# A change to a kernel

A Trainium2 kernel in raw Bass. Each change is traced through the code before it is run; then its result is given, and at the end why.

## The inputs

From the reference program:

~~~python
D_MODEL = 2048
BATCH = 1
SEQ = 256
DEPTH = 1
D_MIX = D_MODEL
D_LRU = D_MIX // 2
D_RET = D_MIX - D_LRU
LRU_BLOCKS = 8
LRU_BLOCK_W = D_LRU // LRU_BLOCKS
CONV_W = 4
LRU_C = 8.0
RET_HEADS = 8
RET_HD = D_RET // RET_HEADS
CHUNK = 128
ROPE_BASE = 10000.0
D_FF = ((8 * D_MODEL + 3 * 256 - 1) // (3 * 256)) * 256
EPS = 1e-6
SPLITS = (D_LRU, 2 * D_LRU, 2 * D_LRU + D_RET, 2 * D_LRU + 2 * D_RET, 2 * D_LRU + 3 * D_RET)
D_IN = 2 * D_LRU + 4 * D_RET
GRID_W = 64
CTX_LEN = 256
D_SGU = D_MODEL // 4
SGU_HEADS = 4
SGU_HD = D_SGU // SGU_HEADS
SGU_CHUNK = 128
D_MLSTM = D_MODEL // 2
MLSTM_HEADS = 4
MLSTM_HD = D_MLSTM // MLSTM_HEADS
MLSTM_CHUNK = 128
QK_CONV = 3
D_POOL = D_MODEL // 4
POOL_WINDOWS = (2, 4, 8, 16)
POOL_GC = D_POOL // len(POOL_WINDOWS)
N_GATES = 2 * 2 * MLSTM_HEADS
OFF_U = 0
OFF_V = OFF_U + D_SGU
OFF_P = OFF_V + D_SGU
OFF_Q = OFF_P + D_POOL
OFF_O = OFF_Q + D_MLSTM
OFF_K = OFF_O + D_MLSTM
OFF_VM = OFF_K + D_MLSTM
OFF_G = OFF_VM + D_MLSTM
def setup_inputs(seed=0):
    out = dict(first_inputs(seed))
    for name, value in second_inputs(seed + 1).items():
        if name != "x":
            out[name + "_2"] = value
    return out
def setup_inputs(seed=0):
    import zlib
    import numpy as np
    out = dict(_drawn_inputs(seed))
    spreads = {}
    factors = {'ln1_w': 2.794,
     'conv_b': 3.105,
     'gate_a_b': 64.0,
     'gate_x_b': 55.733,
     'ret_gn_w': 6.287,
     'ln2_w': 3.99,
     'final_norm_w': 2.784,
     'ctx_2': 4.078,
     'c_ctx_2': 4.571,
     'ada_b_2': 2.953,
     'norm_mix_2': 4.089,
     'norm_ffn_2': 18.908,
     'sgu_norm_2': 8.0,
     'sgu_b_2': 4.675,
     'mlstm_norm_2': 42.419,
     'pool_scale_2': 3.384,
     'qk_conv_2': 3.285}
    for name, (base, spread) in spreads.items():
        noise = np.random.default_rng([zlib.crc32(name.encode()), seed]).standard_normal(out[name].shape)
        drawn = base * np.exp(spread * noise) if base else spread * noise
        out[name] = __import__('jax').numpy.asarray(drawn.astype(out[name].dtype))
    for name, factor in factors.items():
        out[name] = (out[name] * factor).astype(out[name].dtype)
    return out
~~~

## The kernel

This version passes the check below. Parts that the changes do not touch are left out, as marked.

~~~python
from contextlib import ExitStack
import numpy as np
import concourse.bass as bass
from concourse import mybir
ALU = mybir.AluOpType
ACT = mybir.ActivationFunctionType
AX = mybir.AxisListType
F32 = mybir.dt.float32
F32R = mybir.dt.float32r
U32 = mybir.dt.uint32
I32 = mybir.dt.int32
P = 128
NB = 2
T = NB * P
D = 2048
KT = D // P
EPS = 1e-6
# ... lines 18 to 25 stand in the diff
LRU_C = 8.0
HEADS = 8
W_IN_TILES = 6144 // CW
D_FF = 5632
FT = D_FF // CW
# ... lines 31 to 34 left out
GRID_W = 64
MH = 4
MD = 256
# ... lines 38 to 42 left out
CTX_TILES = 2 * D_ML // CW
# ... lines 44 to 47 left out
TOPK = 16
SLOTS = PH * TOPK
GATH = 8
# ... lines 51 to 62 stand in the diff
NCH = S_WQ + OUT_TILES * CPT
Q_IN = 0
Q_OUT = Q_IN + W_IN_TILES
Q_FFN = Q_OUT + OUT_TILES
Q_CTX = Q_FFN + 2 * FT
Q_IN2 = Q_CTX + CTX_TILES
Q_OUT2 = Q_IN2 + W2_TILES
Q_WQ = Q_OUT2 + OUT_TILES
# ... lines 71 to 79 left out
def lin(const, i=None, step=0):
    return const if i is None else i * step + const
def build(nc, a, out, until=99):
    with ExitStack() as ctx:
        sems = {}
        def sem(name):
            if name not in sems:
                sems[name] = ctx.enter_context(nc.semaphore(name))
            return sems[name]
        class Chain:
            def __init__(self, eng, name):
                self.eng, self.sem, self.n = eng, sem(name), 0
            def mark(self, ins):
                self.n += 1
                ins.then_inc(self.sem, 1)
            def sync(self):
                self.eng.wait_ge(self.sem, self.n)
            def __call__(self, ins):
                self.mark(ins)
# ... lines 99 to 105 stand in the diff
        arena = ctx.enter_context(nc.sbuf_tensor("arena", [P, words], F32))
        arena_at = nc.lookup_mloc(arena).addr
        def view(name, where, off, shape, dt=F32):
            return nc.alloc_sbuf_tensor_at(name, [P] + shape, dt, offset=arena_at + 4 * (region[where] + off))
        ident = view("ident", "ident", 0, [P])
        cols = view("cols", "cols", 0, [512])
        modt = view("modt", "modt", 0, [6 * KT, 2])
# ... lines 113 to 121 stand in the diff
        ALLB = DB + bank[0:4]
        small_at = [0]
        def tiny(name, shape, dt=F32):
# ... lines 125 to 129 left out
        def col(name, j=0, n=1, rows=P):
            o, w = COL[name]
            assert j + n <= w
            return cols[0:rows, o + j:o + j + n]
# ... lines 134 to 137 left out
        sc_mix = tiny("sc_mix", [2, KT])
        sc_ffn = tiny("sc_ffn", [KT])
        csil = tiny("csil", [KT, 2])
        lam_t = [tiny(f"lam_t{i}", [LB]) for i in range(5)]
# ... lines 142 to 154 stand in the diff
        rope = view("rope", "C", C1["rope"], [NB, 2, P // 2])
        lru_x = view("lru_x", "TMP", 0, [LB, T + CONV_W - 1])
        lru_b = view("lru_b", "TMP", 0, [LB, T])
        lru_u = view("lru_u", "TMP", LB * (T + CONV_W - 1), [LB, T])
        lru_g = view("lru_g", "TMP", LB * (2 * T + CONV_W - 1), [LB, T])
        rt = [view(f"rt{i}", "TMP", 1024 * i, [KT, P // 2]) for i in range(4)]
# ... lines 161 to 164 left out
        ret_sq = view("ret_sq", "TMP", 0, [NB, HEADS, P])
        FH = view("FH", "P", 0, [CK, T], F32R)
        FL = view("FL", "P", 1024, [CK, T], F32R)
# ... lines 168 to 173 stand in the diff
            return Pin[:, :, 1024 * j:1024 * (j + 1)]
        pool_t = view("pool_t", "C", C2["pool"], [len(PW), NB, T])
        sgu_w = view("sgu_w", "C", C2["sguw"], [SH, P])
# ... lines 177 to 179 left out
        wg = view("wg", "MISC", 776, [KT, NG])
        ctx_x = view("ctx_x", "P", 0, [NB, D])
# ... lines 182 to 270 left out
        @block.sync
        def _(sp):
            sp.dma_start(cols[:, 0:NCOL], a["cols"]).then_inc(sem("cols_landed"), 16)
# ... lines 274 to 289 stand in the diff
            sp.dma_start(out.rearrange("o (b p) d -> p (o b) d", p=P), X[:, :, :]).then_inc(sem("out_stored"), 16)
            sp.wait_ge(sem("out_stored"), 16)
        @block.gpsimd
        def _(pool):
# ... lines 294 to 316 left out
            for table, g0, b in (("u_tab", 0, 0), ("u_tab", SLOTS, 1), ("v_tab", 2 * SLOTS, 0), ("v_tab", 3 * SLOTS, 1)):
                if g0 < 2 * SLOTS:
                    pool.wait_ge(sem("idx_ready"), b + 1)
                with pool.Fori(0, SLOTS // GSTEP) as i:
                    for s in range(GSTEP):
                        if s % GATH == 0:
                            pool.tensor_copy(step_idx[:, s // GATH, :], idx[:, b, bass.ds(lin(s, i, GSTEP), GATH)]).then_inc(
                                sem("step_idx_ready"), 1)
                            pool.wait_ge(sem("step_idx_ready"), lin(g0 // GATH + s // GATH + 1, i, GSTEP // GATH))
                        pool.wait_ge(sem("row_used"), lin(g0 + s + 1, i, GSTEP))
                        pool.sem_inc(sem("gathers"), 1)
                        pool.indirect_dma_start(
                            out=rows_g[:, s % GATH, :], out_offset=None, in_=a[table],
                            in_offset=bass.IndirectOffsetOnAxis(ap=step_idx[:, s // GATH, s % GATH:s % GATH + 1], axis=0),
                        ).then_inc(sem(f"row_landed{s % GATH}"), 16)
        @block.tensor
# ... lines 333 to 339 stand in the diff
                        t = slice(b * P, (b + 1) * P)
                        o = banks[b][:, :]
                        pe.matmul(o, ah[:, k0 + k, t], wh[:, w], start=first and k == 0, stop=False)
                        mm = pe.matmul(o, ah[:, k0 + k, t], wl[:, w], start=False,
                                       stop=al is None and last and k == nk - 1)
                        if al is not None:
                            mm = pe.matmul(o, al[:, k0 + k, t], wh[:, w], start=False, stop=last and k == nk - 1)
                mm.then_inc(split_used, 1)
            def tile(n, q, par, i=None, per=0, qper=0):
                pe.wait_ge(acc_free_act, lin(q + 1, i, qper))
                pe.wait_ge(acc_free_dve, lin(q + 1, i, qper))
                for m in range(CPT):
                    products(n + m, ACC[par], m * CK, CK, i, per, UH, UL, first=m == 0, last=m == CPT - 1)
# ... lines 353 to 364 left out
                    mm.then_inc(sem(name), 1)
            def norm_turned(rows, call, xn):
                pe.wait_ge(sem("xn_ready"), NB * (rows + 1))
# ... lines 368 to 388 stand in the diff
            if until < 2:
                return
            pe.wait_ge(acc_free_act, Q_OUT + 2)
            pe.wait_ge(acc_free_dve, Q_OUT + 2)
# ... lines 393 to 436 left out
            pe.wait_ge(sem("y1_ready"), 2 * LB)
            linear(S_OUT, Q_OUT, OUT_TILES)
            if until < 3:
# ... lines 440 to 450 stand in the diff
                    for m in range(4):
# ... lines 452 to 469 stand in the diff
                g = DB[2]
                for b in range(NB):
                    for k in range(KT):
                        for part in (UH, UL):
                            mm = pe.matmul(g[:, b * NG:(b + 1) * NG], part[:, k, span(b)].bitcast(F32), wg[:, k, :],
                                           start=part is UH and k == 0, stop=part is UL and k == KT - 1)
# ... lines 476 to 492 left out
            def columns(S):
                pe.wait_ge(sem("rows_ready"), S.s + 1)
                kinds = [S.A, S.wk, S.lf, S.ex] if S.lat else [None, S.wk]
                for kind, row in enumerate(kinds):
                    for d in range(2):
                        for n in range(NB):
                            o = ((kind * 2 + d) * NB + n) * MH
                            if row is not None:
                                pe.matmul(DB[2][:, o:o + MH], row[:, d, span(n)], ident[0:MH, 0:MH], start=True, stop=True)
                for d in range(2):
                    for n in range(NB):
                        o = ((4 * 2 + d) * NB + n) * MH
                        mm = pe.matmul(DB[2][:, o:o + MH], dcy[0:MH, d, n:n + 1].to_broadcast([MH, P]), ident[0:MH, 0:MH],
                                       start=True, stop=True)
                mm.then_inc(sem("cols_ps"), 1)
# ... lines 508 to 517 left out
            pe.wait_ge(sem("down_added"), 2 + FT * OUT_TILES)
# ... lines 519 to 581 left out
            for step, d, n in L.steps:
# ... lines 583 to 588 left out
                for h in range(MH):
# ... lines 590 to 599 left out
                    pe.matmul(ACC[h % 2][0][:, 0:VA], wb[:, h % 2, :], L.v1[:, n, h, :], start=True, stop=True).then_inc(
# ... lines 601 to 616 left out
            pe.wait_ge(sem("y2_ready"), KT)
# ... lines 618 to 629 left out
            pe.wait_ge(acc_free_act, Q_WQ + OUT_TILES + 2)
            pe.wait_ge(acc_free_dve, Q_WQ + OUT_TILES + 2)
# ... lines 632 to 640 left out
        @block.scalar
        def _(act):
            chain = Chain(act, "act_chain")
# ... lines 644 to 656 stand in the diff
                pairs = tiles // 2
                last = n0 + tiles * CPT == NCH
                with act.Fori(0, pairs - last) as i:
                    for par in range(2):
                        tile(n0 + CPT * par, lambda: evacuate((q0 + par) % 2, lin(par, i, 2)), i, 2 * CPT)
                for t in range(2 * (pairs - last), tiles):
                    tile(n0 + CPT * t, lambda: evacuate((q0 + t) % 2, t))
            def to(dst, width):
                def evacuate(par, t):
                    act.activation(dst(t), ACC[par][0][:, 0:width], ACT.Copy).then_inc(acc_free_act, 1)
                return evacuate
            def nothing(par, t):
                act.sem_inc(acc_free_act, 1)
# ... lines 670 to 672 left out
            def norm_turned(rows, call, scale, bias=None):
                root(rows)
                for j in range(8):
                    act.wait_ge(sem("xn_turned"), 8 * call + j + 1)
                    for m in range(2):
                        k = 2 * j + m
                        src = ALLB[j][:, m * T:(m + 1) * T]
                        if bias is None:
                            ins = act.activation(UH[:, k, :], src, ACT.Copy, scale=scale(k))
                        else:
                            ins = act.activation(UH[:, k, :], src, ACT.Identity, scale=scale(k), bias=bias(k))
                        ins.then_inc(sem("uh_ready"), 1)
            act.wait_ge(sem("cols_landed"), 16)
# ... lines 686 to 705 stand in the diff
                return
            for j in range(4):
                act.wait_ge(sem("lru_x_turned"), j + 1)
                act.activation(lru_x[:, 2 * j:2 * j + 2, CONV_W - 1:],
                               DB[j][:, :].rearrange("p (b t) -> p b t", t=T), ACT.Copy).then_inc(sem("lru_x_ready"), 1)
# ... lines 711 to 716 left out
            for name, dst, banks, w in (("ba", rg, DB, 0), ("bx", ig, bank[0:4], LB)):
                for b in range(LB):
                    act.wait_ge(sem("lru_gate_ps"), w + b // 2 * 2 + 2)
                    act.activation(dst(b), banks[b // 2][:, (b % 2) * T:(b % 2 + 1) * T], ACT.Sigmoid,
                                   bias=col(name, b)).then_inc(sem("lru_gates_ready"), 1)
# ... lines 722 to 730 left out
            act.activation(UH[:, 0:LB, :], lru_g[:, :, :], ACT.Copy).then_inc(sem("lru_yh_ready"), 1)
            for j in range(8):
                act.wait_ge(sem("qk_turned"), j + 1)
                qk = half(j // 4)
                for m in range(2):
                    ins = act.activation(qk(2 * (j % 4) + m), (DB if j < 4 else bank[0:4])[j % 4][:, m * T:(m + 1) * T],
                                         ACT.Copy)
                ins.then_inc(sem("qk_ready"), 1)
            act.wait_ge(sem("ret_kv"), 1)
            for j in range(2):
                act.activation(ret_r[:, 4 * j:4 * j + 4, :], DB[j][:, :].rearrange("p (h e) -> p h e", e=P),
                               ACT.Copy).then_inc(sem("ret_r_ready"), 1)
            act.activation(Pin[:, :, C_G:C_G + 1024], Pin[:, :, C_G:C_G + 1024], ACT.Silu).then_inc(sem("ret_gate"), 1)
            act.wait_ge(sem("gn_var"), 1)
            act.activation(gn[1][:, :], gn[0][:, :], ACT.Sqrt).then_inc(sem("gn_root"), 1)
            for j in range(4):
                act.wait_ge(sem("ret_turned"), j + 1)
                for m in range(2):
                    h = 2 * j + m
                    act.activation(UH[:, LB + h, :], bank[j][:, m * T:(m + 1) * T], ACT.Copy,
                                   scale=col("gnw", h)).then_inc(sem("ret_yh_ready"), 1)
# ... lines 752 to 784 stand in the diff
            def pads(name, base, banks, pad, done):
                for j in range(4):
                    act.wait_ge(sem(name), base + j + 1)
                    act.activation(pad[:, 2 * j:2 * j + 2, 1:T + 1], banks[j][:, :].rearrange("p (b t) -> p b t", t=T),
                                   ACT.Copy).then_inc(sem(done), 1)
            def keys_turned(S):
# ... lines 791 to 795 left out
                for b in range(MB):
                    ins = act.activation(S.kT(b), S.kT(b), ACT.Copy, scale=float(MD) ** -0.5)
                ins.then_inc(sem("k_silu"), 1)
                if S.lat:
                    act.wait_ge(sem("v1_ready"), 1)
                for j in range(4):
                    act.wait_ge(sem("k_back"), 4 * S.s + j + 1)
                    act.activation(S.k_tok(j // 2, (j % 2) * CW, CW), bank[j][:, :], ACT.Copy).then_inc(sem("k_tok_ready"), 1)
            def gate_rows(S):
# ... lines 805 to 819 left out
                act.sem_inc(sem("rows_exp"), 1)
# ... lines 821 to 832 left out
            act.wait_ge(acc_free_dve, Q_OUT2 + 2)
            act.activation(P2[:, :, O_U:O_P], P2[:, :, O_U:O_P], ACT.Gelu_apprx_tanh).then_inc(sem("sgu_gelu"), 1)
            for g in range(len(PW)):
                act.wait_ge(sem("pool_ps"), g // 2 * 2 + 2)
                act.activation(pool_d[:, g, :], DB[g // 2][:, (g % 2) * T:(g % 2 + 1) * T], ACT.Copy).then_inc(
# ... lines 838 to 853 left out
            for b in range(MB):
                ins = act.activation(qT(b), qT(b), ACT.Silu)
# ... lines 856 to 880 left out
            for j in range(4):
                act.wait_ge(sem("ml_turned"), j + 1)
                for m in range(2):
                    b = 2 * j + m
                    act.activation(UH[:, 4 + b, :], DB[j][:, m * T:(m + 1) * T], ACT.Copy, scale=col("mlnorm", b)).then_inc(
# ... lines 886 to 888 left out
            def spread(q, dst):
                for j in range(4):
                    act.wait_ge(sem("spread_ps"), 4 * q + j + 1)
                    act.activation(dst[:, j * CW:(j + 1) * CW], DB[j][:, :], ACT.Copy).then_inc(sem("spread_ready"), 1)
# ... lines 893 to 896 left out
            act.wait_ge(sem("u_ready"), KT * 5)
# ... lines 898 to 901 left out
            for j in range(8):
                act.wait_ge(sem("pq_turned"), j + 1)
                act.activation(q_t[:, 2 * j:2 * j + 2, :], ALLB[j][:, :].rearrange("p (b t) -> p b t", t=T),
                               ACT.Copy).then_inc(sem("q_t_ready"), 1)
            for j in range(8):
                act.wait_ge(sem("key_ps"), j + 1)
                act.activation(key_s[:, j // 4, 4 * (j % 4):4 * (j % 4) + 4, :],
                               ALLB[j][:, :].rearrange("p (b t) -> p b t", t=NKEY), ACT.Copy).then_inc(sem("key_s_ready"), 1)
# ... lines 910 to 921 left out
        def _(dve):
            link = Chain(dve, "dve_chain")
            def lo(n, i=None, per=0):
# ... lines 925 to 935 stand in the diff
                pairs = tiles // 2
                last = n0 + tiles * CPT == NCH
                with dve.Fori(0, pairs - last) as i:
                    for par in range(2):
                        tile(n0 + CPT * par, lambda: evacuate((q0 + par) % 2, lin(par, i, 2)), i, 2 * CPT)
                for t in range(2 * (pairs - last), tiles):
                    tile(n0 + CPT * t, lambda: evacuate((q0 + t) % 2, t))
            def to(dst, width):
                def evacuate(par, t):
                    dve.tensor_copy(dst(t), ACC[par][1][:, 0:width]).then_inc(acc_free_dve, 1)
                return evacuate
            def add_to_x(par, t):
                for b in range(NB):
                    x = X[:, b, bass.ds(t * CW, CW)]
                    ins = dve.tensor_tensor(x, ACC[par][b][:, :], x, ALU.add)
                ins.then_inc(acc_free_dve, 1)
            def norm_rows(call, x, xn):
# ... lines 953 to 955 left out
                dve.tensor_scalar(ms[:, :], ss[:, :], 1.0 / D, EPS, ALU.mult, ALU.add).then_inc(sem("ms_ready"), 1)
# ... lines 957 to 961 left out
            def norm_turned(rows, call, x, xn, scale, bias=None):
                norm_rows(rows, x, xn)
                for k in range(KT):
                    src = ALLB[k // 2][:, (k % 2) * T:(k % 2 + 1) * T]
                    dve.wait_ge(sem("uh_ready"), KT * call + k // 2 * 2 + 2)
                    if bias is None:
                        ins = dve.scalar_tensor_tensor(UL[:, k, :], src, scale(k), UH[:, k, :].bitcast(F32), ALU.mult,
                                                       ALU.subtract)
                    else:
# ... lines 971 to 981 stand in the diff
            dve.scalar_tensor_tensor(lam_t[0][:, :], col("lam", 0, LB), -1.0, col("lam", 0, LB), ALU.mult, ALU.max).then_inc(sem("lam_abs"), 1)
            dve.wait_ge(sem("lam_exp"), 1)
            link(dve.tensor_scalar(s[:, :], z[:, :], 2.0, None, ALU.add))
# ... lines 985 to 991 left out
            link(dve.tensor_tensor(acc[:, :], acc[:, :], s[:, :], ALU.mult))
            link(dve.tensor_scalar(e[:, :], col("lam", 0, LB), -1.0, 0.0, ALU.mult, ALU.max))
# ... lines 994 to 1018 stand in the diff
            if until < 2:
                return
# ... lines 1021 to 1031 left out
            dve.sem_inc(sem("lru_u_ready"), 1)
# ... lines 1033 to 1048 left out
            dve.tensor_tensor(UL[:, 0:LB, :], lru_g[:, :, :], UH[:, 0:LB, :].bitcast(F32), ALU.subtract).then_inc(
# ... lines 1050 to 1052 left out
            dve.wait_ge(acc_free_act, Q_OUT + 2)
            dve.wait_ge(acc_free_dve, Q_OUT + 2)
            for b in range(NB):
# ... lines 1056 to 1063 left out
                dve.sem_inc(sem("rope_ready"), 1)
# ... lines 1065 to 1069 left out
            for j in range(4):
                dve.wait_ge(sem("ret_scores"), j + 1)
                for m in range(2):
                    h = 2 * j + m
                    ins = dve.tensor_tensor(ret_s[:, h, :, :], DB[j][:, m * T:(m + 1) * T].rearrange("p (n q) -> p n q", q=P),
                                            decay[:, h:h + 1, :].to_broadcast([P, NB, P]), ALU.mult)
                ins.then_inc(sem("ret_s_ready"), 1)
# ... lines 1077 to 1102 left out
            for h in range(HEADS):
                dve.wait_ge(sem("ret_yh_ready"), h // 2 * 2 + 2)
                dve.scalar_tensor_tensor(UL[:, LB + h, :], bank[h // 2][:, (h % 2) * T:(h % 2 + 1) * T], col("gnw", h),
                                         UH[:, LB + h, :].bitcast(F32), ALU.mult, ALU.subtract).then_inc(
                    sem("y1_ready"), 1)
            linear(S_OUT, Q_OUT, OUT_TILES, add_to_x)
# ... lines 1109 to 1114 stand in the diff
                dve.wait_ge(acc_free_act, lin(Q_FFN + 2 + 2 * (nth + 1), i, 2))
                if i is not None:
                    dve.wait_ge(sem("ff_turned"), lin(nth, i, 1))
                for b in range(NB):
                    ins = dve.tensor_tensor(ff[:, b, :], ACC[1][b][:, :], ff_g[:, b, :], ALU.mult)
                ins.then_inc(sem("ff_ready"), 1)
                dve.sem_inc(acc_free_dve, 2)
            def turned(i=None, nth=0):
                for k in range(CK):
                    dve.wait_ge(sem("ffh_ready"), lin(CK * nth + k // 2 * 2 + 2, i, CK))
                    dve.tensor_tensor(FL[:, k, :], bank[2 + k // 2][:, (k % 2) * T:(k % 2 + 1) * T],
                                      FH[:, k, :].bitcast(F32), ALU.subtract).then_inc(sem("ffT_ready"), 1)
            def add_down(n, j, i=None, per=0):
                dve.wait_ge(split_used, lin(n + 1, i, per))
                for b in range(NB):
# ... lines 1130 to 1155 stand in the diff
            norm_rows(2, X, XN)
            dve.wait_ge(sem("xn_ready"), 2 * 3)
            dve.wait_ge(sem("fnw_landed"), 16)
            for b in range(NB):
                link.mark(dve.tensor_tensor(X[:, b, :], XN[:, b, :], fnw[:, :], ALU.mult))
            link.sync()
            dve.sem_inc(sem("x2_ready"), 1)
# ... lines 1163 to 1181 left out
            def gate_rows(S):
# ... lines 1183 to 1198 left out
                for step, d, n in S.steps:
# ... lines 1200 to 1202 left out
                    last = last_of(S.M, d, n)
# ... lines 1204 to 1208 left out
                dve.sem_inc(sem("row_max"), 1)
# ... lines 1210 to 1212 left out
                dve.sem_inc(sem("rows_ready"), 1)
            def columns(S):
                dve.wait_ge(sem("cols_ps"), S.s + 1)
                for k in range(5) if S.lat else (1, 4):
                    w = 2 * NB * MH
                    link.mark(dve.tensor_copy(co[:, k, :, :, :].rearrange("p d n h -> p (d n h)"), DB[2][:, k * w:(k + 1) * w]))
                link.sync()
                dve.sem_inc(sem("co_ready"), 1)
# ... lines 1221 to 1282 left out
            for b in range(NB):
                v = P2[:, b, O_V:O_P]
                ins = dve.scalar_tensor_tensor(v, v, rinv[:, b:b + 1], sgu_n[:, :], ALU.mult, ALU.mult)
            ins.then_inc(sem("sgu_v_ready"), 1)
            dve.wait_ge(sem("sgu_ps"), 1)
            for n in range(NB):
                for h in range(SH):
                    u = P2[:, n, O_U + h * P:O_U + (h + 1) * P]
                    ins = dve.scalar_tensor_tensor(u, DB[n][:, h * P:(h + 1) * P], col("sgub", h), u, ALU.add, ALU.mult)
# ... lines 1292 to 1316 left out
            for step, d, n in L.steps:
# ... lines 1318 to 1321 left out
                for h in range(MH):
# ... lines 1323 to 1331 left out
                    if step == 0:
                        ins = dve.tensor_scalar(y, t[:, 0:MD], den[:, 1:2], None, ALU.mult)
                    else:
                        ins = dve.scalar_tensor_tensor(y, t[:, 0:MD], den[:, 1:2], y, ALU.mult, ALU.add)
# ... lines 1336 to 1362 left out
            def add_gated(par, t):
                for b in range(NB):
                    ins = dve.tensor_tensor(g_tmp[:, b, :], ACC[par][b][:, :], gb1[:, bass.ds(t * CW, CW)], ALU.mult)
                ins.then_inc(sem("gated"), 1)
                dve.wait_ge(sem("gated"), t + 1)
                for b in range(NB):
                    x = X[:, b, bass.ds(t * CW, CW)]
                    ins = dve.tensor_tensor(x, g_tmp[:, b, :], x, ALU.add)
# ... lines 1371 to 1447 left out
            for b in range(NB):
# ... lines 1449 to 1464 left out
                dve.tensor_scalar(ms[:, b:b + 1], ss[:, b:b + 1], 1.0 / D, EPS, ALU.mult, ALU.add).then_inc(sem("fin_ms"), 1)
# ... lines 1466 to 1470 left out
def tables():
# ... lines 1472 to 1482 left out
    rows = T // GRID_W
    pool = np.zeros((P, len(PW), NB, T))
    for g, w in enumerate(PW):
        def box(n):
            i = np.arange(n)
            lo, hi = np.clip(i - w // 2, 0, n), np.clip(i - w // 2 + w, 0, n)
# ... lines 1489 to 1493 left out
    sel = np.zeros((P, 2))
    sel[[0, 2], 0] = sel[[1, 3], 1] = 1.0
# ... lines 1496 to 1498 left out
def chunks(w, rows_first=False):
    k, n = w.shape
    c = w.reshape(k // (CK * P), CK, P, n // CW, CW)
    c = c.transpose(0, 3, 2, 1, 4) if rows_first else c.transpose(3, 0, 2, 1, 4)
    return c.reshape(c.shape[0], c.shape[1], P, CK * CW)
def layout(v):
    t = tables()
    one = {n: np.asarray(x) for n, x in v.items()}
    first = {n: x[0] for n, x in one.items() if n not in ("x", "final_norm_w", "c_ctx_2", "ctx_2", "c_2", "norm_final_2")}
    stream = np.empty((NCH, P, CK * CW), np.float32)
    def put(at, c):
# ... lines 1510 to 1524 stand in the diff
    put(S_WQ, chunks(first["peer_wq_2"]))
    def down_cols(x):
        return np.ascontiguousarray(x.reshape(-1, P).T)
    parts = {"ln1": down_cols(first["ln1_w"]), "ln2": down_cols(first["ln2_w"]), "ba": down_cols(first["gate_a_b"]),
             "bx": down_cols(first["gate_x_b"]), "conv": down_cols(first["conv_w"]), "convb": down_cols(first["conv_b"]),
             "lam": down_cols(first["lru_lambda"]), "gnw": down_cols(first["ret_gn_w"]), "nmix": down_cols(first["norm_mix_2"]),
             "nffn": down_cols(first["norm_ffn_2"]), "ada_b": down_cols(first["ada_b_2"]),
# ... lines 1532 to 1562 left out
~~~

## The check

Each version is built for the chip and then run in the instruction-level simulator with its race detector on. The run must end, and the outputs must be finite and agree with the reference within bounds. A version can fail by a data race, a semaphore race, a deadlock, NaN or inf, wrong values, a read of memory that it has not written, or a refusal by the build. The simulator fills memory that was never written with NaN and refuses most reads of bytes that still belong to an earlier tile.

## Change 1, to the kernel above

~~~diff
--- before.py
+++ after.py
@@ -18,8 +18,8 @@
 CW = 512
 CK = 4
 CPT = KT // CK
-RAW = 4
-SPLIT = 2
+SLOTS_W = 4
+LEAD = 2
 D_LRU = 1024
 LB = D_LRU // P
 CONV_W = 4
@@ -51,12 +51,17 @@
 GSTEP = 2 * GATH
 LOWEST = -3.0e38
 ADA_TILES = 6 * D // CW
+ADA_STEP = 2
 OUT_TILES = D // CW
-S_ADA = 0
-S_IN = S_ADA + ADA_TILES * CPT
+FF_FIRST = "gggg" + "uauauaua" + "aaaa"
+FF_STEP = "gggg" + "uauauaua" + "dadadaad"
+FF_LAST = "aad" * 4
+S_IN = 0
 S_OUT = S_IN + W_IN_TILES * CPT
 S_FFN = S_OUT + OUT_TILES * CPT
-S_CTX = S_FFN + 2 * FT * CPT + FT * OUT_TILES
+S_STEP = S_FFN + len(FF_FIRST)
+S_LAST = S_STEP + (FT - 1) * len(FF_STEP)
+S_CTX = S_LAST + len(FF_LAST)
 S_IN2 = S_CTX + CTX_TILES * CPT
 S_OUT2 = S_IN2 + W2_TILES * CPT
 S_WQ = S_OUT2 + OUT_TILES * CPT
@@ -99,7 +104,7 @@
                 self.sync()
         region, words = {}, 0
         for name, n in (("ident", P), ("cols", 512), ("modt", 12 * KT), ("small", 512), ("X", NB * D), ("UH", KT * T),
-                        ("UL", KT * T), ("RAW", RAW * D), ("WH", SPLIT * D), ("WL", SPLIT * D), ("P", 12288),
+                        ("UL", KT * T), ("RAW", SLOTS_W * D), ("WH", SLOTS_W * D), ("P", 12288),
                         ("TMP", 6176), ("C", 3584), ("MISC", 1120)):
             region[name] = words
             words += n
@@ -113,9 +118,9 @@
         X = view("X", "X", 0, [NB, D])
         UH = view("UH", "UH", 0, [KT, T], F32R)
         UL = view("UL", "UL", 0, [KT, T], F32R)
-        raw = view("raw", "RAW", 0, [RAW, CK * CW])
-        WH = view("WH", "WH", 0, [SPLIT, CK * CW], F32R)
-        WL = view("WL", "WL", 0, [SPLIT, CK * CW], F32R)
+        raw = view("raw", "RAW", 0, [SLOTS_W, CK * CW])
+        WH = view("WH", "WH", 0, [SLOTS_W, CK * CW], F32R)
+        WL = view("WL", "RAW", 0, [SLOTS_W, CK * CW], F32R)
         bank = [ctx.enter_context(nc.psum_tensor(f"bank{i}", [P, CW], F32)) for i in range(8)]
         ACC = [bank[0:2], bank[2:4]]
         DB = bank[4:8]
@@ -142,13 +147,12 @@
         p_col = tiny("p_col", [LB])
         n_col = tiny("n_col", [LB])
         gn = [tiny(f"gn{i}", [NB * HEADS]) for i in range(3)]
-        raw_landed = [sem(f"raw_landed{s}") for s in range(RAW)]
+        raw_landed = [sem(f"raw_landed{s}") for s in range(SLOTS_W)]
         hi_ready, lo_ready, split_used = sem("hi_ready"), sem("lo_ready"), sem("split_used")
         acc_free_act, acc_free_dve = sem("acc_free_act"), sem("acc_free_dve")
         Pin = view("Pin", "P", 0, [NB, 6144])
         XN = view("XN", "TMP", 0, [NB, D])
         mod_tmp = view("mod_tmp", "MISC", 0, [2, T])
-        ada_rows = view("ada_rows", "MISC", 0, [2, CW])
         wa = view("wa", "C", C1["wa"], [LB, P])
         wx = view("wx", "C", C1["wx"], [LB, P])
         decay = view("decay", "C", C1["decay"], [HEADS, P])
@@ -168,6 +172,8 @@
         ff_g = view("ff_g", "P", 2048, [NB, CW])
         ff = view("ff", "P", 3072, [NB, CW])
         fnw = view("fnw", "P", 4096, [D])
+        cond = view("cond", "P", 8192, [KT, P], F32R)
+        ada_rows = view("ada_rows", "P", 10240, [ADA_STEP, CW])
         def half(j):
             return lambda b: Pin[:, b // 4, 1024 * j + (b % 4) * T:1024 * j + (b % 4 + 1) * T]
         def wide(j):
@@ -274,16 +280,16 @@
             sp.dma_start(ident[:, :], a["ident"]).then_inc(sem("ident_landed"), 16)
             def load_chunk(c, s):
                 sp.dma_start(raw[:, s, :], a["wstream"][c]).then_inc(raw_landed[s], 16)
-            for s in range(RAW):
+            for s in range(SLOTS_W):
                 load_chunk(s, s)
-            loads = [S_IN, S_OUT, S_FFN, S_CTX, S_IN2, S_IN2, S_OUT2, S_OUT2, NCH, NCH]
-            with sp.Fori(1, min(loads[min(until, 9)] + RAW, NCH) // RAW) as i:
-                for s in range(RAW):
-                    sp.wait_ge(lo_ready, lin(s + 1 - RAW, i, RAW))
-                    load_chunk(lin(s, i, RAW), s)
+            loads = [S_OUT, S_OUT, S_FFN, S_CTX, S_IN2, S_IN2, S_OUT2, S_OUT2, NCH, NCH]
+            with sp.Fori(1, min(loads[min(until, 9)] + SLOTS_W, NCH) // SLOTS_W) as i:
+                for s in range(SLOTS_W):
+                    sp.wait_ge(split_used, lin(s + 1 - SLOTS_W, i, SLOTS_W))
+                    load_chunk(lin(s, i, SLOTS_W), s)
             if until < 9:
-                for s in range(RAW):
-                    sp.wait_ge(raw_landed[s], 16 * (min(loads[until] + RAW, NCH) // RAW))
+                for s in range(SLOTS_W):
+                    sp.wait_ge(raw_landed[s], 16 * (min(loads[until] + SLOTS_W, NCH) // SLOTS_W))
                 sp.wait_ge(sem("cols_landed"), 16)
                 return
             sp.wait_ge(sem("out_ready"), NB)
@@ -333,7 +339,7 @@
         def _(pe):
             def products(n, banks, k0, nk, i, per, ah, al, blocks=NB, first=True, last=True):
                 pe.wait_ge(lo_ready, lin(n + 1, i, per))
-                wh, wl = WH[:, n % SPLIT, :], WL[:, n % SPLIT, :]
+                wh, wl = WH[:, n % SLOTS_W, :], WL[:, n % SLOTS_W, :]
                 for k in range(nk):
                     w = slice(k * CW, (k + 1) * CW)
                     for b in range(blocks):
@@ -368,21 +374,7 @@
                 turn(lambda j, m: xn[:, m % 2, (2 * j + m // 2) * P:(2 * j + m // 2 + 1) * P], ALLB, "xn_turned")
             def u_ready(call):
                 pe.wait_ge(sem("u_ready"), KT * (call + 1))
-            pe.wait_ge(sem("cond_ready"), 1)
-            pe.wait_ge(sem("cols_landed"), 16)
             pe.wait_ge(sem("ident_landed"), 16)
-            with pe.Fori(0, ADA_TILES // 2) as i:
-                for par in range(2):
-                    for m in range(CPT):
-                        products(S_ADA + CPT * par + m, [ACC[par][0]], m * CK, CK, i, 2 * CPT, UH, None, blocks=1,
-                                 first=m == 0, last=m == CPT - 1)
-                    pe.wait_ge(sem("ada_rows_ready"), lin(par + 1, i, 2))
-                    for j in range(CW // P):
-                        mm = pe.matmul(DB[par][:, 2 * j:2 * j + 2], ada_rows[0:4, par, j * P:(j + 1) * P],
-                                       col("sel", 0, 2, rows=4), start=True, stop=True)
-                    mm.then_inc(sem("ada_cols"), 1)
-            if until < 1:
-                return
             norm_turned(0, 0, XN)
             u_ready(0)
             linear(S_IN, Q_IN, W_IN_TILES)
@@ -440,11 +432,36 @@
                 return
             norm_turned(1, 1, XN)
             u_ready(1)
-            def down(n0, i=None, per=0, nth=0):
-                pe.wait_ge(sem("ffT_ready"), lin(CK * (nth + 1), i, CK))
-                for j in range(OUT_TILES):
-                    pe.wait_ge(sem("down_added"), lin(2 + OUT_TILES * nth + j - 1, i, OUT_TILES))
-                    products(n0 + j, DB[2 * (j % 2):2 * (j % 2) + 2], 0, CK, i, per, FH, FL)
+            def step(kinds, n, i=None, tile=0, down=0):
+                m = dict.fromkeys(kinds, 0)
+                for p, kind in enumerate(kinds):
+                    at, k = n + p, m[kind]
+                    m[kind] += 1
+                    if k == 0 and kind in "gu":
+                        q = Q_FFN + 2 * tile + "gu".index(kind)
+                        pe.wait_ge(acc_free_act, lin(q + 1, i, 2))
+                        pe.wait_ge(acc_free_dve, lin(q + 1, i, 2))
+                    if kind == "g":
+                        if k == 0 and tile:
+                            pe.wait_ge(sem("mod_ready"), lin(ADA_STEP * tile, i, ADA_STEP))
+                        products(at, ACC[0], k * CK, CK, i, len(FF_STEP), UH, UL, first=k == 0, last=k == CPT - 1)
+                    elif kind == "u":
+                        if k == 0 and tile:
+                            pe.wait_ge(sem("ffT_ready"), lin(CK * tile, i, CK))
+                        products(at, ACC[1], k * CK, CK, i, len(FF_STEP), UH, UL, first=k == 0, last=k == CPT - 1)
+                    elif kind == "a":
+                        if k == 0:
+                            pe.wait_ge(acc_free_act, lin(Q_FFN + 4 + 2 * min(tile, FT - 1), i, 2))
+                            if tile == FT:
+                                pe.wait_ge(sem("mod_ready"), ADA_STEP * FT)
+                        r = k % CPT
+                        products(at, [ACC[0][k // CPT]], r * CK, CK, i, len(FF_STEP), cond, None, blocks=1, first=r == 0,
+                                 last=r == CPT - 1)
+                    else:
+                        if k == 0:
+                            pe.wait_ge(sem("ffT_ready"), lin(CK * (down + 1), i, CK))
+                        pe.wait_ge(sem("down_added"), lin(2 + OUT_TILES * down + k - 1, i, OUT_TILES))
+                        products(at, DB[2 * (k % 2):2 * (k % 2) + 2], 0, CK, i, len(FF_STEP), FH, FL)
             def turn_ff(i=None, nth=0):
                 pe.wait_ge(sem("ff_ready"), lin(nth + 1, i, 1))
                 for j in range(2):
@@ -452,18 +469,23 @@
                         k = 2 * j + m // 2
                         mm = pe.transpose(bank[2 + j][:, m * P:(m + 1) * P], ff[:, m % 2, k * P:(k + 1) * P], ident[:, :])
                 mm.then_inc(sem("ff_turned"), 1)
-            FPT = 2 * CPT + OUT_TILES
-            tile(S_FFN, Q_FFN, 0)
-            tile(S_FFN + CPT, Q_FFN + 1, 1)
+            def ada_turned(i=None, nth=0):
+                for t in range(ADA_STEP):
+                    pe.wait_ge(sem("ada_rows_ready"), lin(ADA_STEP * nth + t + 1, i, ADA_STEP))
+                    for j in range(CW // P):
+                        mm = pe.matmul(ACC[0][t][:, 2 * j:2 * j + 2], ada_rows[0:4, t, j * P:(j + 1) * P],
+                                       col("sel", 0, 2, rows=4), start=True, stop=True)
+                    mm.then_inc(sem("ada_cols"), 1)
+            pe.wait_ge(sem("cond_ready"), 1)
+            step(FF_FIRST, S_FFN)
             turn_ff()
+            ada_turned()
             with pe.Fori(0, FT - 1) as i:
-                n = S_FFN + 2 * CPT
-                tile(n, Q_FFN + 2, 0, i, FPT, 2)
-                pe.wait_ge(sem("ffT_ready"), lin(CK, i, CK))
-                tile(n + CPT, Q_FFN + 3, 1, i, FPT, 2)
-                down(n + 2 * CPT, i, FPT)
+                step(FF_STEP, S_STEP, i, tile=1)
+                ada_turned(i, 1)
                 turn_ff(i, 1)
-            down(S_CTX - OUT_TILES, nth=FT - 1)
+            step(FF_LAST, S_LAST, tile=FT, down=FT - 1)
+            ada_turned(nth=FT)
             if until < 4:
                 return
             def gates(s):
@@ -644,13 +666,11 @@
             def hi(n, i=None, per=0):
                 if i is None and n >= NCH:
                     return
-                act.wait_ge(raw_landed[n % RAW], lin(16 * (n // RAW + 1), i, 16 * per // RAW))
-                if n >= SPLIT or i is not None:
-                    act.wait_ge(split_used, lin(n + 1 - SPLIT, i, per))
-                act.activation(WH[:, n % SPLIT, :], raw[:, n % RAW, :], ACT.Copy).then_inc(hi_ready, 1)
+                act.wait_ge(raw_landed[n % SLOTS_W], lin(16 * (n // SLOTS_W + 1), i, 16 * per // SLOTS_W))
+                act.activation(WH[:, n % SLOTS_W, :], raw[:, n % SLOTS_W, :], ACT.Copy).then_inc(hi_ready, 1)
             def tile(n, evacuate, i=None, per=0):
                 for m in range(CPT):
-                    hi(n + SPLIT + m, i, per)
+                    hi(n + LEAD + m, i, per)
                 act.wait_ge(split_used, lin(n + CPT, i, per))
                 evacuate()
             def linear(n0, q0, tiles, evacuate):
@@ -686,20 +706,11 @@
             for r, name in enumerate(("c", "cctx")):
                 chain.mark(act.activation(csil[:, :, r], col(name, 0, KT), ACT.Silu))
             chain.sync()
-            act.activation(UH[:, :, 0:2], csil[:, :, :], ACT.Copy).then_inc(sem("cond_hi"), 1)
             act.wait_ge(sem("lam_abs"), 1)
             act.activation(lam_t[1][:, :], lam_t[0][:, :], ACT.Exp, scale=-1.0).then_inc(sem("lam_exp"), 1)
-            hi(0)
-            hi(1)
-            with act.Fori(0, ADA_TILES // 2) as i:
-                for par in range(2):
-                    def rows():
-                        act.activation(ada_rows[0:4, par, :], ACC[par][0][0:4, :], ACT.Copy).then_inc(
-                            sem("ada_rows_ready"), 1)
-                    tile(S_ADA + CPT * par, rows, i, 2 * CPT)
+            for m in range(LEAD):
+                hi(m)
             act.sem_inc(acc_free_act, 2)
-            if until < 1:
-                return
             norm_turned(0, 0, lambda k: col("ln1", k))
             linear(S_IN, Q_IN, W_IN_TILES, to(lambda t: Pin[:, 0, bass.ds(t * CW, CW)], CW))
             if until < 2:
@@ -752,33 +763,37 @@
             linear(S_OUT, Q_OUT, OUT_TILES, nothing)
             if until < 3:
                 return
+            act.activation(cond[:, :, 0:2], csil[:, :, :], ACT.Copy).then_inc(sem("cond_hi"), 1)
             norm_turned(1, 1, lambda k: col("ln2", k))
-            def gate(n, i=None, per=0, nth=0):
-                def evacuate():
-                    if i is not None:
-                        act.wait_ge(sem("ff_ready"), lin(nth, i, 1))
-                    for b in range(NB):
-                        ins = act.activation(ff_g[:, b, :], ACC[0][b][:, :], ACT.Silu)
-                    ins.then_inc(acc_free_act, 2)
-                tile(n, evacuate, i, per)
+            def step(kinds, n, i=None, tile=0):
+                m = dict.fromkeys(kinds, 0)
+                for p, kind in enumerate(kinds):
+                    hi(n + LEAD + p, i, len(FF_STEP))
+                    m[kind] += 1
+                    if kind == "g" and m[kind] == CPT:
+                        act.wait_ge(split_used, lin(n + p + 1, i, len(FF_STEP)))
+                        if tile:
+                            act.wait_ge(sem("ff_ready"), lin(tile, i, 1))
+                        for b in range(NB):
+                            ins = act.activation(ff_g[:, b, :], ACC[0][b][:, :], ACT.Silu)
+                        ins.then_inc(acc_free_act, 2)
+                    if kind == "a" and m[kind] % CPT == 0:
+                        t = m[kind] // CPT - 1
+                        act.wait_ge(split_used, lin(n + p + 1, i, len(FF_STEP)))
+                        if tile:
+                            act.wait_ge(sem("ada_cols"), lin(ADA_STEP * (tile - 1) + t + 1, i, ADA_STEP))
+                        act.activation(ada_rows[0:4, t, :], ACC[0][t][0:4, :], ACT.Copy).then_inc(sem("ada_rows_ready"), 1)
             def turned(i=None, nth=0):
                 act.wait_ge(sem("ff_turned"), lin(nth + 1, i, 1))
                 for k in range(CK):
                     act.activation(FH[:, k, :], bank[2 + k // 2][:, (k % 2) * T:(k % 2 + 1) * T], ACT.Copy).then_inc(
                         sem("ffh_ready"), 1)
-            FPT = 2 * CPT + OUT_TILES
-            gate(S_FFN)
-            for m in range(CPT):
-                hi(S_FFN + CPT + SPLIT + m)
+            step(FF_FIRST, S_FFN)
             turned()
             with act.Fori(0, FT - 1) as i:
-                n = S_FFN + 2 * CPT
-                gate(n, i, FPT, 1)
-                for m in range(CPT + OUT_TILES):
-                    hi(n + CPT + SPLIT + m, i, FPT)
+                step(FF_STEP, S_STEP, i, tile=1)
                 turned(i, 1)
-            for m in range(OUT_TILES):
-                hi(S_CTX - OUT_TILES + SPLIT + m)
+            step(FF_LAST, S_LAST, tile=FT)
             if until < 4:
                 return
             root(2)
@@ -925,11 +940,11 @@
                 if i is None and n >= NCH:
                     return
                 dve.wait_ge(hi_ready, lin(n + 1, i, per))
-                dve.tensor_tensor(WL[:, n % SPLIT, :], raw[:, n % RAW, :], WH[:, n % SPLIT, :].bitcast(F32),
+                dve.tensor_tensor(WL[:, n % SLOTS_W, :], raw[:, n % SLOTS_W, :], WH[:, n % SLOTS_W, :].bitcast(F32),
                                   ALU.subtract).then_inc(lo_ready, 1)
             def tile(n, evacuate, i=None, per=0):
                 for m in range(CPT):
-                    lo(n + SPLIT + m, i, per)
+                    lo(n + LEAD + m, i, per)
                 dve.wait_ge(split_used, lin(n + CPT, i, per))
                 evacuate()
             def linear(n0, q0, tiles, evacuate):
@@ -971,11 +986,7 @@
                         link(dve.tensor_scalar(mod_tmp[:, k % 2, :], src, scale(k), bias(k), ALU.mult, ALU.add))
                         ins = dve.tensor_tensor(UL[:, k, :], mod_tmp[:, k % 2, :], UH[:, k, :].bitcast(F32), ALU.subtract)
                     ins.then_inc(sem("u_ready"), 1)
-            link.mark(dve.memset(UH[:, :, 4:P].bitcast(F32), 0.0))
-            dve.wait_ge(sem("cond_hi"), 1)
-            link.mark(dve.tensor_tensor(UH[:, :, 2:4], csil[:, :, :], UH[:, :, 0:2].bitcast(F32), ALU.subtract))
-            link.sync()
-            dve.sem_inc(sem("cond_ready"), 1)
+            dve.wait_ge(sem("cols_landed"), 16)
             o = COL["ada_b"][0]
             link(dve.tensor_copy(modt[:, :, :], cols[:, o:o + 6 * KT].unsqueeze(2).to_broadcast([P, 6 * KT, 2])))
             z, s, s2, acc, e = lam_t[1], lam_t[2], lam_t[3], lam_t[4], lam_t[0]
@@ -994,25 +1005,9 @@
             link(dve.scalar_tensor_tensor(acc[:, :], acc[:, :], 2.0, e[:, :], ALU.mult, ALU.add))
             link.mark(dve.tensor_scalar(p_col[:, :], acc[:, :], LRU_C, None, ALU.mult))
             dve.tensor_scalar(n_col[:, :], acc[:, :], -LRU_C, None, ALU.mult).then_inc(sem("lam_ready"), 1)
-            lo(0)
-            lo(1)
-            with dve.Fori(0, ADA_TILES // 2) as i:
-                for par in range(2):
-                    def columns():
-                        dve.wait_ge(sem("ada_cols"), lin(par + 1, i, 2))
-                        m = modt[:, bass.ds(lin(4 * par, i, 8), 4), :]
-                        dve.tensor_tensor(m, DB[par][:, 0:8].rearrange("p (j r) -> p j r", r=2), m, ALU.add).then_inc(
-                            sem("mod_ready"), 1)
-                    tile(S_ADA + CPT * par, columns, i, 2 * CPT)
+            for m in range(LEAD):
+                lo(m)
             dve.sem_inc(acc_free_dve, 2)
-            dve.wait_ge(sem("mod_ready"), ADA_TILES)
-            for r in range(2):
-                link(dve.scalar_tensor_tensor(sc_mix[:, r, :], modt[:, KT:2 * KT, r], 1.0, col("nmix", 0, KT), ALU.add,
-                                              ALU.mult))
-            link(dve.scalar_tensor_tensor(sc_ffn[:, :], modt[:, 4 * KT:5 * KT, 0], 1.0, col("nffn", 0, KT), ALU.add,
-                                          ALU.mult))
-            if until < 1:
-                return
             dve.wait_ge(sem("x_landed"), 16)
             norm_turned(0, 0, X, XN, lambda k: col("ln1", k))
             linear(S_IN, Q_IN, W_IN_TILES, to(lambda t: Pin[:, 1, bass.ds(t * CW, CW)], CW))
@@ -1109,6 +1104,11 @@
             dve.wait_ge(acc_free_dve, Q_FFN + 2)
             if until < 3:
                 return
+            link.mark(dve.memset(cond[:, :, 4:P].bitcast(F32), 0.0))
+            dve.wait_ge(sem("cond_hi"), 1)
+            link.mark(dve.tensor_tensor(cond[:, :, 2:4], csil[:, :, :], cond[:, :, 0:2].bitcast(F32), ALU.subtract))
+            link.sync()
+            dve.sem_inc(sem("cond_ready"), 1)
             norm_turned(1, 1, X, XN, lambda k: col("ln2", k))
             dve.sem_inc(sem("down_added"), 2)
             def up(i=None, nth=0):
@@ -1130,26 +1130,32 @@
                     x = X[:, b, j * CW:(j + 1) * CW]
                     ins = dve.tensor_tensor(x, DB[2 * (j % 2) + b][:, :], x, ALU.add)
                 ins.then_inc(sem("down_added"), 1)
-            FPT = 2 * CPT + OUT_TILES
-            for m in range(2 * CPT):
-                lo(S_FFN + SPLIT + m)
-            dve.wait_ge(split_used, S_FFN + 2 * CPT)
-            up()
+            def step(kinds, n, i=None, tile=0):
+                m = dict.fromkeys(kinds, 0)
+                for p, kind in enumerate(kinds):
+                    lo(n + LEAD + p, i, len(FF_STEP))
+                    m[kind] += 1
+                    if kind == "u" and m[kind] == CPT:
+                        dve.wait_ge(split_used, lin(n + p + 1, i, len(FF_STEP)))
+                        up(i, tile)
+                    if kind == "d":
+                        add_down(n + p, m[kind] - 1, i, len(FF_STEP))
+            def modulation(i=None, nth=0):
+                for t in range(ADA_STEP):
+                    dve.wait_ge(sem("ada_cols"), lin(ADA_STEP * nth + t + 1, i, ADA_STEP))
+                    w = CW // P
+                    m = modt[:, bass.ds(lin(w * (ADA_STEP * nth + t), i, w * ADA_STEP), w), :]
+                    dve.tensor_tensor(m, ACC[0][t][:, 0:2 * w].rearrange("p (j r) -> p j r", r=2), m, ALU.add).then_inc(
+                        sem("mod_ready"), 1)
+            step(FF_FIRST, S_FFN)
             turned()
+            modulation()
             with dve.Fori(0, FT - 1) as i:
-                n = S_FFN + 2 * CPT
-                for m in range(2 * CPT):
-                    lo(n + SPLIT + m, i, FPT)
-                dve.wait_ge(split_used, lin(n + 2 * CPT, i, FPT))
-                up(i, 1)
-                for j in range(OUT_TILES):
-                    lo(n + 2 * CPT + SPLIT + j, i, FPT)
-                    add_down(n + 2 * CPT + j, j, i, FPT)
+                step(FF_STEP, S_STEP, i, tile=1)
+                modulation(i, 1)
                 turned(i, 1)
-            n = S_CTX - OUT_TILES
-            for j in range(OUT_TILES):
-                lo(n + SPLIT + j)
-                add_down(n + j, j)
+            step(FF_LAST, S_LAST)
+            modulation(nth=FT)
             dve.wait_ge(sem("down_added"), 2 + FT * OUT_TILES)
             if until < 4:
                 return
@@ -1510,15 +1516,18 @@
         c = c.reshape(-1, P, CK * CW)
         stream[at:at + len(c)] = c
     w2 = first["w_in_2"]
-    put(S_ADA, chunks(first["ada_w_2"]))
     put(S_IN, chunks(first["w_in"]))
     put(S_OUT, chunks(first["w_out"]))
     gate, up, down = chunks(first["w_ffn_gate"]), chunks(first["w_ffn_up"]), chunks(first["w_ffn_down"], True)
+    ada = chunks(first["ada_w_2"])
     at = S_FFN
     for i in range(FT + 1):
-        for part in ([gate[i], up[i]] if i < FT else []) + ([down[i - 1]] if i else []):
-            put(at, part)
-            at += len(part)
+        rest = {"g": list(gate[i]), "u": list(up[i])} if i < FT else {}
+        rest["a"] = list(ada[ADA_STEP * i:ADA_STEP * (i + 1)].reshape(-1, P, CK * CW))
+        rest["d"] = list(down[i - 1]) if i else []
+        for kind in FF_FIRST if i == 0 else FF_STEP if i < FT else FF_LAST:
+            stream[at] = rest[kind].pop(0)
+            at += 1
     put(S_CTX, chunks(w2[:, O_K:O_G]))
     put(S_IN2, chunks(w2[:, :O_G]))
     put(S_OUT2, chunks(first["w_out_2"]))
~~~

### Trace

1. Hunks in order.
- Constants: RAW/SPLIT become `SLOTS_W = 4`, `LEAD = 2`. The ada chunks leave the front of the stream and are woven into the FFN through `FF_FIRST`, `FF_STEP` and `FF_LAST`.
- Memory: region WL is dropped and WL is viewed on RAW. `cond` is at P 8192 and `ada_rows` at P 10240.
- SP: loads wait on `split_used`.
- PE: the ada loop is removed, and `step` and `ada_turned` use ACC[0], ACC[1], DB, `mod_ready` and `ada_cols`.
- ACT: `hi` loses its `split_used` wait, the cond copy is moved, and `step` is new.
- DVE: in-place `lo`, the cond block moved, the ada loop and the `sc_mix`/`sc_ffn` block removed, `step` and `modulation` new.
- Host: stream packing.

2. Stream counts. `FF_FIRST` has 4+8+4 = 16 entries: 4 g, 4 u, 8 a. `FF_STEP` has 4+8+8 = 20: 4 g, 4 u, 4+4 a, 4 d. `FF_LAST` has 12: 8 a, 4 d. With FT = 11 the total is 16 + 200 + 12 = 228. The old layout held 96 ada plus 132 FFN chunks, also 228, so NCH is unchanged. The a entries are 8 + 80 + 8 = 96 = 24 tiles × 4. The host pops `ada[2i:2i+2]`, i = 0..11, which is exactly 24 tiles.

3. Slots. Does load n overwrite a slot in use? SP at i=1, s=0 loads chunk 4 after `split_used` ≥ 1; in general it waits for n-3, so product n-4 is complete. ACT writes WH slot n%4 only after `raw_landed` reaches 16*(n//4+1), and that load followed the same wait. This closes the missing `split_used` wait in `hi`. The loop stride 20 is a multiple of 4 and adds 16*20//4 = 80 = five loads per slot.

4. In-place `lo`. It reads raw and WH and writes WL over raw, element onto the same element. `hi_ready` orders ACT's read of raw before it. The Trainium skill's VectorE page gives `tensor_tensor` no two-port mode, so there is no split of the pattern that would write ahead of reads. The output is 4-byte in SBUF, and both inputs cover all partitions from 0.

5. Accumulator gates, tile 0. `acc_free_act` enters at Q_FFN+2. The g and u waits are Q_FFN+1 and +2. The first a waits for Q_FFN+4, and ACT's gate evacuation at p=3 adds 2, reaching it; ACT has already issued hi for p=5. In the loop at i=0 the first a waits for Q_FFN+6 after the second gate. At i=9 it waits for +24; the last step also waits for 4+2*10 = +24, and eleven gates give 2+22 = 24. For `acc_free_dve`, loop u waits for Q_FFN+4+2i, supplied by the previous `up`.

6. Can ACC[0] be overwritten before modulation reads it? Loop g waits for `mod_ready` ≥ 2+2i; modulation adds two per tile. The last a waits for 22 = 2*11. `ada_turned` writes bank t only after `ada_rows_ready` ≥ 2*nth+t+1, when ACT's read of that bank is done. While ACT reads bank 0, PE writes bank 1: a different bank. ACT reuses ada_rows after `ada_cols` ≥ 2i+t+1 in the loop and 21+t at the end, against 22 already produced.

7. Down path. Product k waits for `down_added` ≥ 2+4i+k-1, so add k-2 is complete; at the end the constant is 42+k-1. `ffT_ready` ≥ 4(i+1) in the loop and 44 at the end match four per turned tile. `turn_ff` waits for `ff_ready` ≥ i+2, and DVE's `up(i, 1)` supplies it inside its step.

8. Is there a cycle? In the loop PE does step, `ada_turned`, `turn_ff`; DVE does step, `modulation`, `turned`; ACT does step, `turned`. Modulation waits on `ada_turned`, which waits on rows that ACT makes inside step. Then `turn_ff` frees ACT's `turned`, then DVE's. In the first pass DVE turns before modulation, and PE likewise runs `turn_ff` first. At each `split_used` wait ACT and DVE have already issued chunk n+2, so PE is fed. No cycle appears.

9. New buffers. `cond` covers P words 8192 to 10240 and `ada_rows` 10240 to 11264, inside 12288 and above fnw's end at 6144. Columns 0:2 come from ACT, 2:4 and 4:128 from DVE, and PE waits for `cond_ready`, which follows `cond_hi` and `link.sync()`. All of cond is thus written before its first read. Pin's old bytes there: ACT's copy follows the S_OUT products, which follow `y1_ready`. Some Pin readers are left out of view, so nothing is rested on them. PE's removed `cols_landed` wait is covered by the chain through `cond_ready`.

10. Removed DVE block, item by item. The cond block reappears under the `until < 3` test. The ada column adds reappear as `modulation`, writing modt 4*(2*nth+t), ending at 96 = 6*KT. The `mod_ready` ≥ ADA_TILES wait does not reappear. The removed writes are `link(dve.scalar_tensor_tensor(sc_mix[:, r, :], modt[:, KT:2 * KT, r], 1.0, col("nmix", 0, KT)...` and the one into `sc_ffn[:, :]`. Does any plus line restore them? After `modulation(nth=FT)` comes only the `down_added` wait and the `until < 4` return, then the unchanged `norm_rows(2, X, XN)`. No plus line names sc_mix or sc_ffn.

11. Could a left-out part restore them? Those parts are untouched, and hunk offsets agree: the DVE hunk moves 26 lines to 32 at 1130, and the next is 1510 to 1516. The tiles remain declared: `sc_mix = tiny("sc_mix", [2, KT])`, `sc_ffn = tiny("sc_ffn", [KT])`. Their readers are in left-out lines, but these are the (1+scale)*norm factors of the second block, the `scale(k)` argument of the bias form of `norm_turned`, and no other printed line uses nmix or nffn. The modulated norm after the first FFN would therefore read a small tile that nothing has filled.

12. Weighing. Stream, slots, banks and semaphores close for the FFN. The certain fault is the missing production of sc_mix and sc_ffn, independent of schedule. It is expected to be met at the first modulated norm as a read of never-written SBUF. The first-block work should run through before it.

Verdict before the run: it reads memory that it has not written, or goes out of bounds (chance of passing: 4 in 100).

### Result

The version read memory that it had not written, or went out of bounds.

~~~text
RuntimeError: Attempt to read data for sbuf tensor sc_mix_62 (id: 20) accessed memory that's uninitialized
~~~

## Trying a fix

Step 10 found it: the change drops the `mod_ready` wait and both scale computations. The message names `sc_mix_62`, id 20, the tile declared as `sc_mix = tiny("sc_mix", [2, KT])`. The repair waits for all 24 modulation additions, then fills `sc_mix` and its unwritten twin `sc_ffn`.

~~~diff
--- before.py
+++ after.py
@@ -1157,4 +1157,10 @@
             step(FF_LAST, S_LAST)
             modulation(nth=FT)
+            dve.wait_ge(sem("mod_ready"), ADA_TILES)
+            for r in range(2):
+                link(dve.scalar_tensor_tensor(sc_mix[:, r, :], modt[:, KT:2 * KT, r], 1.0, col("nmix", 0, KT), ALU.add,
+                                              ALU.mult))
+            link(dve.scalar_tensor_tensor(sc_ffn[:, :], modt[:, 4 * KT:5 * KT, 0], 1.0, col("nffn", 0, KT), ALU.add,
+                                          ALU.mult))
             dve.wait_ge(sem("down_added"), 2 + FT * OUT_TILES)
             if until < 4:
~~~

Twelve calls of `modulation` add two each, all ahead of the wait on the same engine, so `mod_ready` reaches 24 = `ADA_TILES` and the wait cannot hang. `link` completes each scale before `norm_rows(2, X, XN)` lets the other engines go on. No buffer is added, and the chain counts stay static. The remaining risk is a fault in the second block, which the stopped run never reached: a likely but unseen overlap in region P, or the reuse of slots past `S_CTX`. Chance of passing: 85 in 100.

The patched version passed the check.

The passing run confirms that the restored wait and writes cure the fault and that `ADA_TILES` is reached; the patched version was not run on a chip. Nothing of the change is given up. The overlap in region P was a guess at left-out lines, and no fault there showed. The forecast's "the second block, which the stopped run never reached" is too wide: the read of `sc_mix` likely stood in that block, and only what follows it was not reached.

## Why change 1 failed

The rule comes from the check: memory must be written before it is read. Before the change, the first DVE section wrote both tiles behind its `mod_ready` wait, ahead of every norm. At that old place the wait could not be met now, since `modulation` runs later on the same engine. A chip would be harmed too (not run): by the code nothing computes these factors, so the norm would be scaled by whatever the SBUF held.

The trace in hindsight. The verdict before the run was right. Step 10 decided it, by listing the removed block item by item and finding that no added line names `sc_mix` or `sc_ffn`. Step 11 is false in "no other printed line uses nmix or nffn": the printed `parts` dictionary in `layout` has `"nmix": down_cols(first["norm_mix_2"])` and `"nffn": down_cols(first["norm_ffn_2"])`. They only pack the inputs, so the finding stands. Step 11 placed the readers in left-out lines by inference, and step 12 rested on that; the message confirms a read of `sc_mix`, not which instruction made it. The patched version keeps the stream, slot and semaphore scheme of steps 2 to 9 unchanged, so their doubts are settled for the simulator.

To carry over. When a change moves a computation to a later phase and deletes its old block, list every tile that the block wrote, including those derived from the final result, and find the new writer of each before its first read.
